# A change to a kernel

A Trainium2 kernel in raw Bass. Each change is traced through the code before it is run; then its result is given, and at the end why.

## The inputs

From the reference program:

~~~python
D_MODEL = 1024
BATCH = 1
SEQ = 512
DEPTH = 2
CHUNK = 64
MEM_LEN = 256
SGU_BLOCK = 128
A_GROUPS = 4
A_WIDTH = D_MODEL // 2
A_GROUP_DIM = A_WIDTH // A_GROUPS
POOL_WINDOWS = (2, 4, 8, 16)
B_WIDTH = D_MODEL // 2
B_GROUP_DIM = B_WIDTH // len(POOL_WINDOWS)
C_WIDTH = D_MODEL
CONV_K = 3
XATTN_HEADS = 4
XATTN_HEAD_DIM = D_MODEL // XATTN_HEADS
D_FF = ((8 * D_MODEL // 3 + 127) // 128) * 128
FFN_CONV_K = 3
LN_EPS = 1e-5
DEEPNORM_ALPHA = (2 * DEPTH) ** 0.25
DEEPNORM_BETA = (8 * DEPTH) ** -0.25
N_EVEN = (DEPTH + 1) // 2
N_ODD = DEPTH // 2
DEPTH_2 = 1
HEAD_DIM = 64
D_RWKV = 512
D_ATT = 512
D_MIX = D_RWKV + D_ATT
N_RWKV_HEADS = D_RWKV // HEAD_DIM
N_ATT_HEADS = D_ATT // HEAD_DIM
LORA_W = 64
LORA_A = 64
N_LEFT_CHUNKS = 8
BAND = (N_LEFT_CHUNKS + 1) * CHUNK
REL_CLIP = 128
N_REL = CHUNK + REL_CLIP
RMS_EPS = 1e-6
GN_EPS = 64e-5
D_SHIFT = 4 * D_RWKV + LORA_W + LORA_A
D_IN = D_SHIFT + 4 * D_ATT
_drawn_inputs = setup_inputs
def setup_inputs(seed=0):
    out = dict(first_inputs(seed))
    for name, value in second_inputs(seed + 1).items():
        if name != "x":
            out[name + "_2"] = value
    return out
def setup_inputs(seed=0):
    import zlib
    import numpy as np
    out = dict(_drawn_inputs(seed))
    spreads = {}
    factors = {'sgu_ln_g': 7.416,
     'sgu_ln_b': 8.0,
     'sgu_b': 2.964,
     'ffn_conv_b': 8.0,
     'b_ada_2': 4.616,
     'w2_2': 5.457,
     'k_k_2': 39.01,
     'k_a_2': 6.187,
     'lnx_g_2': 4.535,
     'lnx_b_2': 26.996,
     'q_norm_g_2': 8.0,
     'k_norm_g_2': 8.0,
     'rel_bias_2': 6.832}
    for name, (base, spread) in spreads.items():
        noise = np.random.default_rng([zlib.crc32(name.encode()), seed]).standard_normal(out[name].shape)
        drawn = base * np.exp(spread * noise) if base else spread * noise
        out[name] = jnp.asarray(drawn.astype(out[name].dtype))
    for name, factor in factors.items():
        out[name] = (out[name] * factor).astype(out[name].dtype)
    return out
~~~

## The kernel

This version passes the check below. Parts that the changes do not touch are left out, as marked.

~~~python
from contextlib import ExitStack
import concourse.bass as bass
from concourse import mybir
F = mybir.dt.float32
FR = mybir.dt.float32r
ALU = mybir.AluOpType
ACT = mybir.ActivationFunctionType
AX = mybir.AxisListType
P = 128
D = 1024
T = 512
DFF = 2816
ALPHA = 4.0 ** 0.25
NR = 4
NH = 5
# ... lines 16 to 27 left out
        self.sem, self.step, self.engine, self.latest = sem, step, engine, latest
        self.counted, self.values, self.n = counted, {}, 0
    def up(self, *names):
        self.n += self.step
        for name in names:
            self.values[name] = self.n
        self.latest[self.engine] = (self.sem, self.n)
        return self.sem, self.step
    def at(self, name):
        return self.sem, 1 if self.counted is None else self.counted[name]
# ... lines 38 to 40 left out
        self.idle, self.holder, self.place, self.former = list(range(8)), {}, {}, {}
# ... lines 42 to 45 left out
    def back(self, *names):
        self.idle += [self.place[name] for name in names]
    def tile(self, name):
        return self.tiles[self.place[name]]
# ... lines 50 to 54 left out
    def empties(self, name, sig, *events):
        got = sig.up(*events)
        self.values[name] = (sig.sem, sig.n)
        return got
def build(nc, I, out):
    with ExitStack() as ctx:
        def sb(name, shape, dt=F):
            return ctx.enter_context(nc.sbuf_tensor(name, shape, dt))
# ... lines 63 to 68 stand in the diff
        CST = sb("CST", [P, 144])
        VEC = sb("VEC", [P, 384])
        SM = sb("SM", [P, 256])
        with ExitStack() as operands:
            XH, XL = [operands.enter_context(nc.sbuf_tensor(name, [P, 8, T], FR)) for name in ("XH", "XL")]
            WH, WL = [[operands.enter_context(nc.sbuf_tensor(f"{name}{i}", [P, 2, 512], FR)) for i in range(NH)]
                      for name in ("WH", "WL")]
            MH, ML = [operands.enter_context(nc.sbuf_tensor(name, [P, 8, 256], FR)) for name in ("MH", "ML")]
        YH, YL = sb("YH", [P, 8, T]), sb("YL", [P, 8, T])
        VH, VL = [[sb(f"{name}{i}", [P, 2, 512]) for i in range(NH)] for name in ("VH", "VL")]
        LAST = sb("LAST", [P, 4096])
        PS = [ctx.enter_context(nc.psum_tensor(f"ps{i}", [P, 512], F)) for i in range(8)]
        d_x = nc.dram_tensor("spill_x", (P, 4096), F, kind="Internal").ap()
        d_g = nc.dram_tensor("spill_g", (P, 2048), F, kind="Internal").ap()
# ... lines 83 to 88 stand in the diff
                sems[name] = ctx.enter_context(nc.semaphore(name))
            return sems[name]
        blank, counted = Blank(), None
        for engines in (None, nc):
            latest, sigs = {}, {}
            def sig(name, engine, step=1):
                if name not in sigs:
# ... lines 96 to 103 stand in the diff
                counted = ({k: s.values for k, s in sigs.items()}, ps.values)
            else:
                block = ctx.enter_context(nc.Block())
                block.tensor(runs[0])
                block.vector(runs[1])
# ... lines 109 to 116 stand in the diff
    stats = SM[:, 64:112].rearrange("p (t j s) -> p t j s", t=4, j=2)
    mv = SM[:, 112:120].rearrange("p (t s) -> p t s", s=2)
    vr, rs = SM[:, 120:124], SM[:, 124:128]
    def big(off, n, a=None):
        v = BIG[:, off:off + n]
        return v if a is None else v.rearrange("p (a b) -> p a b", a=a)
    def late(off, n, a=None):
        v = LATE[:, off:off + n] if off < 4096 else LAST[:, off - 4096:off - 4096 + n]
        return v if a is None else v.rearrange("p (a b) -> p a b", a=a)
# ... lines 126 to 132 left out
    chunks, first = [], {}
    def w_cols(w, k0, pieces):
        v = w[k0:k0 + 256, :].rearrange("(k p) n -> p k n", p=P)
        at, got = 0, []
# ... lines 137 to 141 left out
        first[stage] = len(chunks)
# ... lines 143 to 145 left out
        first[stage] = len(chunks)
# ... lines 147 to 157 left out
    def pair(q):
        return min(2, 11 - 2 * q)
    def w_fast(l):
        first["ffn", l] = len(chunks)
        w = I["ffn_w_down"][l]
# ... lines 163 to 177 stand in the diff
            for b, c0 in enumerate((512, 1024, 0)):
# ... lines 179 to 231 left out
    gemm, turn = sig("gemm", "PE"), sig("turn", "PE")
    x_hi, x_lo = sig("x_hi", "A"), sig("x_lo", "V")
# ... lines 234 to 237 left out
    rel_in, rel_out, early_in = [sig(n, "dma", 16) for n in ("rel_in", "rel_out", "early_in")]
    ada_in = [sig(f"ada_in{i}", "dma", 16) for i in range(4)]
    kv_out = sig("kv_out", "A")
    start_v = sig("start_v", "V")
    ln_v, ln_g = sig("ln_v", "V"), sig("ln_g", "G")
    mix_pe, mix_a, mix_v, mix_g = sig("mix_pe", "PE"), sig("mix_a", "A"), sig("mix_v", "V"), sig("mix_g", "G")
    xa_pe, xa_a, xa_v = sig("xa_pe", "PE"), sig("xa_a", "A"), sig("xa_v", "V")
# ... lines 245 to 253 stand in the diff
            i = made["hi"]
            w = chunks[i][1]
            e.wait_ge(*w_in[raw_of[i]].at(i))
            if before(half_of, i) is not None:
                e.wait_ge(*gemm.at(("used", before(half_of, i))))
            if half_of[i] > 2 and i >= n_out2:
                e.wait_ge(*x_lo.at(("y2", 7)))
            e.activation(halves_of(i)[0][:, :, 0:w], raw(i)[:, :, 0:w], ACT.Copy).then_inc(*w_hi.up(i))
            made["hi"] += 1
    def lo_to(e, n):
        while made["lo"] < min(n, n_chunks):
# ... lines 265 to 268 left out
            e.tensor_tensor(wl[:, :, 0:w], raw(i)[:, :, 0:w], wh[:, :, 0:w].bitcast(F),
                            ALU.subtract).then_inc(*w_lo.up(i))
            made["lo"] += 1
    def load_to(e, n):
        while made["w"] < min(n, n_chunks):
            i = made["w"]
# ... lines 275 to 282 stand in the diff
                else:
                    to = raw(i)[:, at[0]:at[1], 0:w] if type(at) is tuple else raw(i)[:, :, at:at + w]
                e.dma_start(to, src).then_inc(*w_in[raw_of[i]].up(i))
            made["w"] += 1
    def mm3(e, o, lh, ll, rh, rl, start, stop):
        e.matmul(o, lh, rh, start=start, stop=False)
        e.matmul(o, lh, rl, start=False, stop=False)
        return e.matmul(o, ll, rh, start=False, stop=stop)
    def xa_x(kt, t):
        return XH[:, kt, 128 * t:128 * t + 128], XL[:, kt, 128 * t:128 * t + 128]
    def gemm_t(e, stage, nm, ntok=T, side=None, ready=None, order=(0, 1, 2, 3)):
        i0 = first[stage]
        bs = [ps.take((stage, m)) for m in range(nm)]
        for c in range(4):
            i = i0 + c
            wh, wl = halves_of(i)
            e.wait_ge(*w_lo.at(i))
            for m in range(nm):
                if c == 0:
                    for w in ps.vacant((stage, m)):
                        e.wait_ge(*w)
                for k in range(2):
                    kt = 2 * c + k
                    if ready and m == 0:
                        e.wait_ge(*ready(kt))
                    ms = slice(128 * m, 128 * m + 128)
                    r = mm3(e, bs[m][:, 0:ntok], wh[:, k, ms], wl[:, k, ms], XH[:, kt, 0:ntok], XL[:, kt, 0:ntok],
                            kt == 0, kt == 7)
                    if kt == 7:
                        r.then_inc(*gemm.up((stage, m), *[("used", i)] * (m == nm - 1)))
                    elif m == nm - 1 and k == 1:
                        r.then_inc(*gemm.up(("used", i)))
                if side and m == 1:
                    side()
            if side:
                side()
        ps.back(*[(stage, m) for m in order[:nm]])
    def gemm_c(e, stage, nm, side=None, per=2, each=iter(())):
# ... lines 321 to 368 left out
    def keys_act(e, l, *parts):
        for n in parts:
            hi_to(e, first["kvk", l, n] + 1)
            e.wait_ge(*gemm.at(("kvk", l, n)))
            e.activation(KT[:, n, :], ps.tile(("kvk", l, n))[:, 0:256], ACT.Copy).then_inc(
# ... lines 374 to 382 stand in the diff
                *ps.empties(("kvv", l, n, t), kv_out, ("v", l, n, t)))
    def gemm_late(e, stage, nm, turned, order=(0, 1, 2, 3), fill=None):
        i0 = first[stage]
# ... lines 386 to 415 left out
        i0 = first[stage]
        bs = [ps.take((stage, t)) for t in range(nt)]
        cut = nc4 - 4 if final else nc4
        def part(c, t):
            i = i0 + c
            wh, wl = halves_of(i)
            if t == 0:
                e.wait_ge(*w_lo.at(i))
            if c == 0:
                for w in ps.vacant((stage, t)):
                    e.wait_ge(*w)
            for k in range(2):
                kt = 2 * c + k
                if ready and t == 0:
                    e.wait_ge(*ready(kt))
                xh, xl = xs(kt, t)
                r = mm3(e, bs[t][:, :], xh, xl, wh[:, k, :], wl[:, k, :], kt == 0, kt == 2 * nc4 - 1)
            if c == nc4 - 1:
                r.then_inc(*gemm.up((stage, t), *[("used", i)] * (t == nt - 1)))
            elif t == nt - 1:
                r.then_inc(*gemm.up(("used", i)))
# ... lines 437 to 450 left out
    def turn_pe(e, n, t, src=None, halves=(0, 1)):
# ... lines 452 to 460 left out
    def turn_act(e, n, t, hi=XH, halves=(0, 1)):
# ... lines 462 to 465 left out
    def turn_dve(e, n, t, hi=XH, lo=XL, halves=(0, 1)):
# ... lines 467 to 472 left out
    KT, VT = late(0, 2048, 8), late(2048, 2048, 2)
# ... lines 474 to 543 left out
        e.tensor_copy(rp[:, 319:384], rp[:, 318:319].broadcast_to([8, 65])).then_inc(*start_v.up("rel"))
# ... lines 545 to 547 left out
        at = {
            "fcw0": I["ffn_conv_w"][0].rearrange("k (m c) -> (k m) c", c=P),
            "fcw1": I["ffn_conv_w"][1].rearrange("k (m c) -> (k m) c", c=P),
            "ccw": I["c_conv_w"][0].rearrange("k (m c) -> (k m) c", c=P),
            "fcb0": wide(I["ffn_conv_b"][0:1]), "fcb1": wide(I["ffn_conv_b"][1:2]),
            "rk": I["r_k_2"][0].rearrange("(a b) c -> a (b c)", b=2),
        }
        for name, src in (("psc", "pool_scale"), ("mu", "mu_shift_2"), ("w0", "w0_2"), ("a0", "a0_2"), ("kk", "k_k_2"),
                          ("ka", "k_a_2"), ("lxg", "lnx_g_2"), ("lxb", "lnx_b_2"), ("ng", "norm_g_2"), ("c", "c_2"),
                          ("ba", "b_ada_2")):
            at[name] = wide(I[src])
        got = []
# ... lines 560 to 577 left out
        for dst, src in vec_rows():
# ... lines 579 to 770 left out
    def ab_pool(e):
# ... lines 772 to 778 left out
        e.dma_start(lb, I["sgu_ln_b"][0].partition_broadcast(P)).then_inc(*mixw_in.up("mixw"))
# ... lines 780 to 785 stand in the diff
    def c_pe(e, turned):
# ... lines 787 to 812 left out
    def c_dve(e, turned):
# ... lines 814 to 842 left out
        for j in range(8):
            e.wait_ge(*x_hi.at(("c", j)))
# ... lines 845 to 851 stand in the diff
        if l == 0:
# ... lines 853 to 871 left out
        def turns(h):
            for mt in range(2):
                b = ps.take(("pt", l, h, mt))
                for w in ps.vacant(("pt", l, h, mt)):
                    e.wait_ge(*w)
                e.wait_ge(*xa_v.at(("p", l, h)))
                for t in range(4):
                    r = e.transpose(b[:, 128 * t:128 * t + 128], Pm[h % 3][:, t, 128 * mt:128 * mt + 128], ident)
                r.then_inc(*xa_pe.up(("pt", l, h, mt)))
                ps.back(("pt", l, h, mt))
        def values(h):
            for d in range(2):
                b = ps.take(("pv", l, h, d))
# ... lines 885 to 894 stand in the diff
        scores(1)
# ... lines 896 to 905 left out
    def cross_act(e, l, turned):
# ... lines 907 to 924 left out
        def scores(h):
            i = h % 3
            for tp in range(2):
# ... lines 928 to 931 left out
                for t in (2 * tp, 2 * tp + 1):
                    r = e.activation(Pm[i][:, t, :], v[:, t % 2, :], ACT.Exp, scale=0.0625, bias=mx[:, i, t:t + 1],
                                     accum_out=sm[:, i, t:t + 1])
                    if t % 2:
                        r.then_inc(*ps.empties(("s", l, h, tp), xa_a, ("e", l, h, tp)))
                    else:
                        r.then_inc(*xa_a.up())
        def turns(h):
            for mt in range(2):
# ... lines 941 to 959 stand in the diff
            if h < 3:
# ... lines 961 to 966 stand in the diff
        for b in range(2):
            lo_to(e, first["q", l, b] + 4 + NH)
        def scores(h):
# ... lines 970 to 982 left out
            for t in range(4):
                e.tensor_scalar(Pm[i][:, t, :], Pm[i][:, t, :], sm[:, i, t:t + 1], None,
                                ALU.mult).then_inc(*xa_v.up(("p", l, h)))
        def values(h):
            for d in range(2):
# ... lines 988 to 999 stand in the diff
    acc, one = SCR[:, 2056:2568], SM[:, 56:57]
# ... lines 1001 to 1053 left out
    hT = big(0, 11264, 22)
    gp = [SCR[:, 514 * i:514 * i + 514] for i in range(2)]
    gc = [SCR[:, 1028 + 512 * i:1540 + 512 * i] for i in range(2)]
    def up_pe(e, l, turned):
        side = side_slots(ada_step_pe(e)) if l else None
        if l == 0:
# ... lines 1060 to 1066 stand in the diff
            hi_to(e, first["kvk", 1, 1] + 1)
        turn_act(e, turned, 2)
        turn_act(e, turned, 3)
# ... lines 1070 to 1078 stand in the diff
                gelu_act(e, l, nb, i)
# ... lines 1080 to 1093 stand in the diff
        e.wait_ge(*ffn_v.at(("edge", l, i)))
        if nb:
            e.wait_ge(*ffn_v.at(("h", l, j - 2)))
        e.activation(gp[i][:, 2:514], ps.tile(key)[:, :], ACT.Copy).then_inc(*ps.empties(key, ffn_a, ("g", l, j)))
# ... lines 1098 to 1101 left out
    def up_dve(e, l, turned):
        side = side_slots(ada_step_dve(e))
        for i in range(2):
            e.wait_ge(*xa_a.at(("e", l, 3, 1)))
            e.memset(gp[i][:, 0:2], 0.0).then_inc(*ffn_v.up(("edge", l, i)))
        if l == 0:
            lo_to(e, first["kvk", 1, 1] + 1)
# ... lines 1109 to 1118 stand in the diff
                if l:
                    side()
            if nb < 10:
                lo_to(e, first["up", l, nb] + 4 + NH)
                for i in range(2):
# ... lines 1124 to 1135 stand in the diff
        j, c, g = 2 * nb + i, gc[i], gp[i]
        e.wait_ge(*ffn_a.at(("g", l, j)))
        e.tensor_scalar(c, g[:, 2:514], vec(f"fcw{l}", 44 + j), None, ALU.mult).then_inc(*ffn_v.up())
        e.wait_ge(*latest["V"])
# ... lines 1140 to 1144 left out
    def gated_dve(e, l, nb, i):
        j = 2 * nb + i
        e.wait_ge(*ffn_a.at(("gelu", l, j)))
        e.tensor_tensor(hT[:, j, :], gc[i], ps.tile((("up", l, nb), i))[:, :], ALU.mult).then_inc(
# ... lines 1149 to 1166 stand in the diff
        if name == "A":
            return hT[:, k, :]
        if name == "B":
            return ring[k % 2]
# ... lines 1171 to 1177 stand in the diff
        if name in "AB":
            return x
        if name in "CD":
            return x[:, 0:256 * pair(k)].rearrange("p (k n) -> p k n", n=256)
# ... lines 1182 to 1286 stand in the diff
            return mm3(e, ps.tile(key)[:, :], xh, xl, wh[:, k, :], wl[:, k, :], start, stop)
        for s, (name, k) in enumerate(ITEMS[0:22]):
            e.wait_ge(*w_lo.at(i0 + s))
# ... lines 1290 to 1342 left out
        for u in range(2):
            for q in range(2, 6):
                last(q, u)
# ... lines 1346 to 1368 stand in the diff
        for t in range(2):
# ... lines 1370 to 1380 left out
    def down_dve(e, l):
        n, i0 = ("ffn", l), first["ffn", l]
        limit = n_in2 if l else n_chunks
        def x(t, j):
            return XR[:, t, 512 * j:512 * j + 512]
        def stats_of(t, j):
            e.bn_stats(stats[:, t, j, :], x(t, j)).then_inc(*ln_v.up((n, t, j, "stats")))
        def scaled(t, j, src):
            return e.scalar_tensor_tensor(out=x(t, j), in0=x(t, j), scalar=ALPHA, in1=src, op0=ALU.mult, op1=ALU.add)
        def add(p, t, j):
            key = ("down", l, p, t % 2)
            e.tensor_tensor(x(t, j), x(t, j), ps.tile(key)[:, :], ALU.add).then_inc(*ps.empties(key, ln_v, (n, t, j)))
            e.wait_ge(*ln_v.at((n, t, j)))
        def row(t):
# ... lines 1395 to 1446 stand in the diff
            if l == 0 and t == 3:
# ... lines 1448 to 1467 left out
    s1, ss, rq = SM[:, 172:180], SM[:, 180:184], SM[:, 184:188]
# ... lines 1469 to 1491 left out
    B = [big(2048 * i, 2048) for i in range(6)]
    L = [late(2048 * i, 2048) for i in range(4)]
# ... lines 1494 to 1772 left out
    PER = {"r": 2, "v": 2}
# ... lines 1774 to 1788 left out
        runs = [run]
# ... lines 1790 to 1923 left out
    LW, TA, C = v4(B[0]), v4(B[1]), v4(B[2])
# ... lines 1925 to 2028 left out
        e.activation(B[2], B[2], ACT.Exp, scale=-1.0).then_inc(*pr_a.up("1/p"))
# ... lines 2030 to 2149 left out
    def b3(key, at=0, n=4):
# ... lines 2151 to 2167 left out
        turns, ka_at, nv_at = turns_of(t)
# ... lines 2169 to 2253 left out
        turns, ka_at, nv_at = turns_of(t)
# ... lines 2255 to 2277 left out
        turns, ka_at, nv_at = turns_of(t)
# ... lines 2279 to 2442 left out
                e.tensor_reduce(gm, y, AX.X, ALU.add).then_inc(*nm_v.up(("sum", t)))
# ... lines 2444 to 2548 left out
        runs = list(runs)
# ... lines 2550 to 2569 left out
        late = four_behind(att_pe_run(e))
# ... lines 2571 to 2583 left out
        late = four_behind(att_act_run(e))
# ... lines 2585 to 2602 left out
        late = four_behind(att_dve_run(e))
# ... lines 2604 to 2689 left out
    def gpsimd(e):
        e.memset(one, 1.0).then_inc(*ada_g.up("one"))
        start_pool(e)
        ab_pool(e)
# ... lines 2694 to 2701 stand in the diff
                for t in range(4):
# ... lines 2703 to 2705 left out
                k = l + (after == "mix")
# ... lines 2707 to 2712 stand in the diff
        start_sync(e)
# ... lines 2714 to 2717 left out
        for nb in range(1, 11):
# ... lines 2719 to 2771 left out
    arrays, I = {}, {}
# ... lines 2773 to 2777 left out
        I[name] = nc.dram_tensor(name, a.shape, _mybir.dt.from_np(a.dtype), kind="ExternalInput").ap()
# ... lines 2779 to 2782 left out
~~~

## The check

Each version is built for the chip and then run in the instruction-level simulator with its race detector on. The run must end, and the outputs must be finite and agree with the reference within bounds. A version can fail by a data race, a semaphore race, a deadlock, NaN or inf, wrong values, a read of memory that it has not written, or a refusal by the build. The simulator fills memory that was never written with NaN and refuses most reads of bytes that still belong to an earlier tile.

## Change 1, to the kernel above

~~~diff
--- before.py
+++ after.py
@@ -63,6 +63,9 @@
         XR = sb("XR", [P, 4, D])
         RAW = [sb(f"RAW{i}", [P, 2, 512]) for i in range(NR)]
         GB = sb("GB", [P, 2048])
+        with ExitStack() as rounded:
+            BIGR, LATER, SCRR = [rounded.enter_context(nc.sbuf_tensor(name, [P, n], FR))
+                                 for name, n in (("BIGR", 12288), ("LATER", 4096), ("SCRR", 3136))]
         BIG = sb("BIG", [P, 12288])
         LATE = sb("LATE", [P, 4096])
         SCR = sb("SCR", [P, 3136])
@@ -83,6 +86,7 @@
         d_b = nc.dram_tensor("spill_b", (P, 2048), F, kind="Internal").ap()
         d_rel = nc.dram_tensor("rel_padded", (8, 384), F, kind="Internal").ap()
         d_sum = [nc.dram_tensor(f"weight_sums{l}", (11, P, 4, 512), F, kind="Internal").ap() for l in range(2)]
+        d_tok = [nc.dram_tensor(f"token_sums{l}", (11, P, 768), F, kind="Internal").ap() for l in range(2)]
         sems = {}
         def semaphore(name):
             if name not in sems:
@@ -96,8 +100,8 @@
                     sigs[name] = Sig(semaphore(name), step, engine, latest, counted and counted[0][name])
                 return sigs[name]
             ps = Banks(PS, counted and counted[1])
-            runs = programs(nc, I, out, sig, ps, latest, XR, XH, XL, RAW, WH, WL, VH, VL, MH, ML, GB, BIG, LATE, LAST, SCR,
-                            CST, VEC, SM, d_x, d_g, d_b, d_rel, d_sum)
+            runs = programs(nc, I, out, sig, ps, latest, XR, XH, XL, RAW, WH, WL, VH, VL, MH, ML, GB, BIG, BIGR, LATE, LATER, LAST, SCR, SCRR,
+                            CST, VEC, SM, d_x, d_g, d_b, d_rel, d_sum, d_tok)
             if engines is None:
                 for run in runs:
                     run(blank)
@@ -109,8 +113,8 @@
                 block.scalar(runs[2])
                 block.gpsimd(runs[3])
                 block.sync(runs[4])
-def programs(nc, I, out, sig, ps, latest, XR, XH, XL, RAW, WH, WL, VH, VL, MH, ML, GB, BIG, LATE, LAST, SCR, CST,
-             VEC, SM, d_x, d_g, d_b, d_rel, d_sum):
+def programs(nc, I, out, sig, ps, latest, XR, XH, XL, RAW, WH, WL, VH, VL, MH, ML, GB, BIG, BIGR, LATE, LATER, LAST, SCR, SCRR, CST,
+             VEC, SM, d_x, d_g, d_b, d_rel, d_sum, d_tok):
     ident = CST[:, 0:128]
     invc = CST[:, 128:144]
     nhalf = SM[:, 0:32]
@@ -163,15 +167,15 @@
         for name, k in FAST:
             if name == "a":
                 chunks.append(([((0, 1), 512, w[128 * k:128 * k + 128, 0:512].unsqueeze(1)),
-                                ((1, 2), 512, d_sum[l][k][:, 1:2, :])], 512, (l, k)))
+                                ((1, 2), 512, d_sum[l][k][:, 2:3, :])], 512, ("t1", l, k)))
             if name == "b":
-                chunks.append(([((0, 1), 512, d_sum[l][k][:, 0:1, :]), ((1, 2), 512, d_sum[l][k][:, 3:4, :])], 512, (l, k)))
+                chunks.append(([((0, 2), 512, d_sum[l][k][:, 0:2, :])], 512, ("t3", l, k)))
             if name == "c":
                 chunks.append(([((0, 2), 512, w[1408 + 128 * k:1536 + 128 * k, :].rearrange("p (k n) -> p k n", k=2))],
                                512, None))
             if name == "e":
                 v = d_sum[l][2 * k:2 * k + pair(k)]
-                chunks.append(([((0, pair(k)), 512, v[:, :, 2, :].rearrange("k p n -> p k n"))], 512, (l, 2 * k + pair(k) - 1)))
+                chunks.append(([((0, pair(k)), 512, v[:, :, 3, :].rearrange("k p n -> p k n"))], 512, ("t4", l, 2 * k + pair(k) - 1)))
     w_keys(0, 0, 1, 2, 3, 4, 5, 6)
     for l in range(2):
         if l == 0:
@@ -245,9 +249,9 @@
     ffn_a, ffn_v = sig("ffn_a", "A"), sig("ffn_v", "V")
     ada_pe, ada_v, ada_g = sig("ada_pe", "PE"), sig("ada_v", "V"), sig("ada_g", "G")
     c_a = sig("c_act", "A")
-    sum_in, sum_out = [[sig(f"sum_{n}{h}", "dma", 16) for h in range(2)] for n in ("in", "out")]
-    sum_g, dn_g, dn_a = sig("sum_g", "G"), sig("dn_g", "G"), sig("dn_a", "A")
-    x_lo_g = sig("x_lo_g", "G")
+    sum_in = {name: [sig(f"sum_{name}{g}", "dma", 16) for g in range(2)] for name in ("t1", "t2", "t3", "t4")}
+    tok_out, tok_in = sig("tok_out", "dma", 16), [sig(f"tok_in{i}", "dma", 16) for i in range(2)]
+    dn_a = sig("dn_a", "A")
     made = {"hi": 0, "lo": 0, "w": 0}
     def hi_to(e, n):
         while made["hi"] < min(n, n_chunks):
@@ -275,8 +279,9 @@
             if before(raw_of, i) is not None:
                 e.wait_ge(*w_lo.at(before(raw_of, i)))
             if chunks[i][2] is not None:
-                for h in range(2):
-                    e.wait_ge(*sum_out[h].at(chunks[i][2]))
+                what, l, k = chunks[i][2]
+                for name in (("t2", "t3") if what == "t3" else (what,)):
+                    e.wait_ge(*sum_in[name][k // 6].at(l))
             for at, w, src in chunks[i][0]:
                 if at is None:
                     to = columns(raw(i), w)
@@ -374,9 +379,6 @@
                 *ps.empties(("kvk", l, n), kv_out, ("k", l, n)))
     def values_act(e, l, n):
         hi_to(e, first["kvv", l, n] + 2)
-        if (l, n) == (1, 0):
-            for h in range(2):
-                e.wait_ge(*sum_out[h].at((0, 10)))
         for t in range(2):
             e.wait_ge(*gemm.at(("kvv", l, n, t)))
             e.activation(VT[:, t, 256 * n:256 * n + 256], ps.tile(("kvv", l, n, t))[:, 0:256], ACT.Copy).then_inc(
@@ -780,6 +782,7 @@
         e.memset(xb[:, :, 0:16], 0.0).then_inc(*mix_g.up())
         e.memset(pp[0][:, 0:16], 0.0).then_inc(*mix_g.up())
         e.memset(pp[1][:, 0:16], 0.0).then_inc(*mix_g.up("edges"))
+        sums_pool(e, 0, 0)
         for t in range(4):
             norm_pool(e, "sgu", t)
     ch, cv = big(0, 4112, 8), big(4112, 4096, 8)
@@ -845,7 +848,9 @@
             e.tensor_tensor(XL[:, j, :], cv[:, j, :], XH[:, j, :].bitcast(F), ALU.subtract).then_inc(*x_lo.up(("c", j)))
     qT = big(0, 4096, 8)
     Pm = [big(4096 + 1024 * i, 1024, 4) for i in range(3)]
-    PT = [big(7168 + 1024 * i, 1024, 2) for i in range(2)]
+    PTh, PTl = [[v.rearrange("p (a b) -> p a b", a=2) for v in pair]
+                for pair in ((BIGR[:, 7168:8192], BIGR[:, 8192:9216]), (BIGR[:, 11264:12288], SCRR[:, 2048:3072]))]
+    Vh, Vl = [v.rearrange("p (a b) -> p a b", a=2) for v in (BIGR[:, 9216:11264], SCRR[:, 0:2048])]
     mx = SM[:, 32:44].rearrange("p (i t) -> p i t", i=3)
     sm = SM[:, 44:56].rearrange("p (i t) -> p i t", i=3)
     def cross_pe(e, l, turned):
@@ -885,10 +890,11 @@
                 for w in ps.vacant(("pv", l, h, d)):
                     e.wait_ge(*w)
                 for mt in range(2):
-                    e.wait_ge(*xa_a.at(("pt", l, h, mt)))
-                    e.wait_ge(*kv_out.at(("v", l, h, 1)))
-                    r = e.matmul(b[:, :], VT[:, mt, 256 * h + 128 * d:256 * h + 128 * d + 128], PT[h % 2][:, mt, :],
-                                 start=mt == 0, stop=mt == 1)
+                    e.wait_ge(*xa_v.at(("ptl", l, h, mt)))
+                    e.wait_ge(*xa_v.at(("vl", l, h)))
+                    c = slice(256 * h + 128 * d, 256 * h + 128 * d + 128)
+                    r = mm3(e, b[:, :], Vh[:, mt, c], Vl[:, mt, c],
+                            PTh[h % 2][:, mt, :], PTl[h % 2][:, mt, :], mt == 0, mt == 1)
                 r.then_inc(*xa_pe.up(("pv", l, h, d)))
                 ps.back(("pv", l, h, d))
         scores(0)
@@ -941,19 +947,27 @@
                 e.wait_ge(*xa_pe.at(("pt", l, h, mt)))
                 if h >= 2:
                     e.wait_ge(*xa_pe.at(("pv", l, h - 2, 1)))
-                e.activation(PT[h % 2][:, mt, :], ps.tile(("pt", l, h, mt))[:, :], ACT.Copy).then_inc(
-                    *ps.empties(("pt", l, h, mt), xa_a, ("pt", l, h, mt)))
+                e.activation(PTh[h % 2][:, mt, :], ps.tile(("pt", l, h, mt))[:, :], ACT.Copy).then_inc(
+                    *xa_a.up(("pt", l, h, mt)))
+        def memory(h):
+            c = slice(256 * h, 256 * h + 256)
+            e.wait_ge(*kv_out.at(("v", l, h, 1)))
+            e.activation(Vh[:, :, c], VT[:, :, c], ACT.Copy).then_inc(*xa_a.up(("vh", l, h)))
         def values(h):
             for d in range(2):
                 e.wait_ge(*xa_pe.at(("pv", l, h, d)))
                 e.activation(XH[:, 2 * h + d, :], ps.tile(("pv", l, h, d))[:, :], ACT.Copy).then_inc(
                     *x_hi.up(("xa", l, 2 * h + d)))
         scores(0)
+        memory(0)
         scores(1)
+        memory(1)
         scores(2)
         turns(0)
         values_act(e, l, 3)
         turns(1)
+        memory(2)
+        memory(3)
         values(0)
         scores(3)
         for h in range(1, 4):
@@ -961,6 +975,8 @@
                 turns(h + 1)
             values(h)
     def cross_dve(e, l, turned):
+        if l == 0:
+            e.wait_ge(*rel_out.at("rel"))
         lo_to(e, first["kvk", l, 6 if l else 7] + 1)
         turn_dve(e, turned, 2)
         turn_dve(e, turned, 3)
@@ -988,12 +1004,29 @@
                 e.wait_ge(*x_hi.at(("xa", l, 2 * h + d)))
                 e.tensor_tensor(XL[:, 2 * h + d, :], ps.tile(("pv", l, h, d))[:, :], XH[:, 2 * h + d, :].bitcast(F),
                                 ALU.subtract).then_inc(*ps.empties(("pv", l, h, d), x_lo, ("xa", l, 2 * h + d)))
+        def memory(h):
+            c = slice(256 * h, 256 * h + 256)
+            e.wait_ge(*xa_a.at(("vh", l, h)))
+            e.tensor_tensor(Vl[:, :, c], VT[:, :, c], Vh[:, :, c].bitcast(F), ALU.subtract).then_inc(*xa_v.up(("vl", l, h)))
+        def turns(h):
+            for mt in range(2):
+                e.wait_ge(*xa_a.at(("pt", l, h, mt)))
+                e.tensor_tensor(PTl[h % 2][:, mt, :], ps.tile(("pt", l, h, mt))[:, :], PTh[h % 2][:, mt, :].bitcast(F),
+                                ALU.subtract).then_inc(*ps.empties(("pt", l, h, mt), xa_v, ("ptl", l, h, mt)))
         scores(0)
+        memory(0)
         scores(1)
+        memory(1)
         scores(2)
+        turns(0)
+        turns(1)
         values(0)
+        memory(2)
+        memory(3)
         scores(3)
         for h in range(1, 4):
+            if h < 3:
+                turns(h + 1)
             values(h)
     mod = SM[:, 148:172]
     ada = [late(1024 * i, 1024, 2) for i in range(4)]
@@ -1060,7 +1093,7 @@
             keys_pe(e, 1, 0)
         gemm_late(e, ("up", l, 0), 4, turned, (2, 0, 3, 1), None if l else lambda: keys_pe(e, 1, 1))
         for nb in range(1, 11):
-            gemm_t(e, ("up", l, nb), 4, side=side, order=(2, 0, 3, 1))
+            gemm_t(e, ("up", l, nb), 4, side=side, order=(2, 0, 3, 1) if nb < 10 else (2, 3))
     def up_act(e, l, turned):
         if l == 0:
             keys_act(e, 1, 0)
@@ -1070,9 +1103,9 @@
         if l == 0:
             keys_act(e, 1, 1)
         for nb in range(10):
-            if (l, nb) == (1, 9):
-                item_hi(e, 1, 0)
-                item_hi(e, 1, 1)
+            if nb == 9:
+                item_hi(e, l, 0)
+                item_hi(e, l, 1)
             hi_to(e, first["up", l, nb] + 4 + NH)
             for i in range(2):
                 gate_act(e, l, nb, i)
@@ -1080,14 +1113,10 @@
         hi_to(e, first["up", l, 10] + 3 + NH)
         for i in range(2):
             gate_act(e, l, 10, i)
-            item_hi(e, l, i if l == 0 else 2 + i)
+            item_hi(e, l, 2 + i)
         hi_to(e, first["up", l, 10] + 4 + NH)
         gelu_act(e, l, 10, 0)
-        if l == 0:
-            item_hi(e, 0, 2)
         gelu_act(e, l, 10, 1)
-        if l == 0:
-            item_hi(e, 0, 3)
     def gate_act(e, l, nb, i):
         j, key = 2 * nb + i, (("up", l, nb), 2 + i)
         e.wait_ge(*gemm.at(key))
@@ -1109,10 +1138,14 @@
         turn_dve(e, turned, 2)
         turn_dve(e, turned, 3)
         for nb in range(11):
-            if (l, nb) == (1, 9):
-                item_lo(e, 1, 0)
-                item_lo(e, 1, 1)
+            if nb == 9:
+                item_lo(e, l, 0)
+                item_lo(e, l, 1)
+            if nb > 6:
+                token_sums(e, l, 2 * nb - 13)
             for c in range(4 if nb else 0):
+                if nb > 5 and c == 2:
+                    token_sums(e, l, 2 * nb - 12)
                 if l:
                     side()
                 lo_to(e, first["up", l, nb] + min(c + 1, 3 if nb == 10 else 4) + NH)
@@ -1124,12 +1157,10 @@
                     conv_dve(e, l, nb, i)
                     gated_dve(e, l, nb, i)
         conv_dve(e, l, 10, 0)
-        if l == 0:
-            item_lo(e, 0, 0)
+        item_lo(e, l, 2)
         conv_dve(e, l, 10, 1)
+        item_lo(e, l, 3)
         gated_dve(e, l, 10, 0)
-        if l == 0:
-            item_lo(e, 0, 1)
         gated_dve(e, l, 10, 1)
         lo_to(e, first["up", l, 10] + 4 + NH)
     def conv_dve(e, l, nb, i):
@@ -1149,18 +1180,68 @@
             *ps.empties((("up", l, nb), i), ffn_v, ("h", l, j)))
     ITEMS = [(name.upper(), k) for name, k in FAST if name in "ab"]
     ITEMS += [(name, q) for q in range(6) for name in "CD"] + [("E", q) for q in range(6)]
-    on_pool = ("B", "D")
     ring = [big(11264 + 512 * i, 512) for i in range(2)]
+    LOADED = [("B", k) for k in range(11)] + [("D", q) for q in range(6)]
     U = [SCR[:, 1028 + 512 * u:1540 + 512 * u] for u in range(2)]
+    Y = [SCR[:, 512 * u:512 * u + 512] for u in range(2)]
+    def token_place(l):
+        return (late(1536, 512), late(2816, 256)) if l == 0 else (late(5120, 512), late(5632, 256))
+    def token_sums(e, l, k):
+        pair_of, last = token_place(l)
+        s3, s2 = pair_of[:, 0:256], pair_of[:, 256:512]
+        a11, a21, a12, a22 = hT[:, k, 0:256], hT[:, k, 256:512], hT[:, 11 + k, 0:256], hT[:, 11 + k, 256:512]
+        if k:
+            e.wait_ge(*tok_out.at((l, k - 1)))
+        elif l == 0:
+            e.wait_ge(*xa_pe.at(("pv", 0, 3, 1)))
+        else:
+            e.wait_ge(*gemm.at(("kvv", 1, 3, 1)))
+        e.wait_ge(*ffn_v.at(("h", l, 11 + k)))
+        e.tensor_tensor(s3, a11, a21, ALU.subtract).then_inc(*ffn_v.up())
+        e.wait_ge(*latest["V"])
+        e.tensor_tensor(a21, a21, a22, ALU.subtract).then_inc(*ffn_v.up(("s1", l, k)))
+        e.wait_ge(*latest["V"])
+        e.tensor_tensor(s2, a21, a11, ALU.subtract).then_inc(*ffn_v.up())
+        e.wait_ge(*latest["V"])
+        e.tensor_tensor(last, a12, s2, ALU.add).then_inc(*ffn_v.up(("s", l, k)))
+    def token_out(e, l, k):
+        pair_of, last = token_place(l)
+        e.wait_ge(*ffn_v.at(("s", l, k)))
+        e.dma_start(d_tok[l][k][:, 0:512], pair_of).then_inc(*tok_out.up())
+        e.dma_start(d_tok[l][k][:, 512:768], last).then_inc(*tok_out.up((l, k)))
+    def token_in(e, l, i):
+        name, k = LOADED[i]
+        if i >= 2:
+            e.wait_ge(*x_lo.at(("item", l, ITEMS.index(LOADED[i - 2]))))
+        elif l == 0:
+            e.wait_ge(*rel_out.at("rel"))
+            e.wait_ge(*xa_pe.at(("pv", 0, 3, 1)))
+        else:
+            e.wait_ge(*xa_pe.at(("pv", 1, 3, 1)))
+        if name == "B":
+            e.wait_ge(*tok_out.at((l, k)))
+            e.dma_start(ring[i % 2], d_tok[l][k][:, 0:512]).then_inc(*tok_in[i % 2].up((l, i)))
+        else:
+            e.wait_ge(*tok_out.at((l, 10)))
+            e.dma_start(ring[i % 2][:, 0:256 * pair(k)].rearrange("p (k n) -> p k n", n=256),
+                        d_tok[l][2 * k:2 * k + pair(k), :, 512:768].rearrange("k p n -> p k n")).then_inc(
+                *tok_in[i % 2].up((l, i)))
     def item_last(n):
         name, q = ITEMS[n]
         if name in "AB":
             return n
         return 22 + min(2 * q + 1, 10) if name in "CD" else 33 + q
+    RINGED = [n for kind in ("AB", "D", "E") for n in range(2, 40) if ITEMS[n][0] in kind]
     def item_home(l, n):
-        if l and n < 4:
-            return [x[:, 2 * n:2 * n + 2, :].rearrange("p a n -> p (a n)") for x in (MH, ML)]
-        s = (n - 4 * l) % 8
+        name, q = ITEMS[n]
+        if n < 2:
+            if l:
+                return [x[:, 2 * n:2 * n + 2, :].rearrange("p a n -> p (a n)") for x in (MH, ML)]
+            return [LATER[:, at:at + 512] for at in ((512, 1024), (2304, 3328))[n]]
+        if name == "C":
+            w = 256 * pair(q)
+            return [BIGR[:, 1024 * q + i * w:1024 * q + i * w + w] for i in range(2)]
+        s = RINGED.index(n) % 8
         return XH[:, s, :], XL[:, s, :]
     def item_from(n):
         name, k = ITEMS[n]
@@ -1171,7 +1252,7 @@
         if name == "C":
             return hT[:, 11 + 2 * k:11 + 2 * k + pair(k), 0:256]
         if name == "D":
-            return hT[:, 2 * k:2 * k + pair(k), 0:256]
+            return ring[(11 + k) % 2][:, 0:256 * pair(k)].rearrange("p (k n) -> p k n", n=256)
         return hT[:, 11 + 2 * k:11 + 2 * k + pair(k), 256:512].rearrange("p k (u n) -> p k u n", u=2)
     def item_view(n, x):
         name, k = ITEMS[n]
@@ -1182,105 +1263,79 @@
         return x.rearrange("p (u k n) -> p k u n", u=2, k=2)[:, 0:pair(k), :, :]
     def item_hi(e, l, n):
         name, k = ITEMS[n]
-        if l and n < 4:
-            for h in range(2):
-                e.wait_ge(*sum_out[h].at((1, 10)))
-        elif n < 8 + 4 * l:
+        if n < 2:
+            e.wait_ge(*(gemm.at(("kvv", 1, 3, 1)) if l else xa_pe.at(("pv", 0, 3, 1))))
+        elif name == "C":
+            for a in range(2 * k, 2 * k + pair(k)):
+                e.wait_ge(*x_lo.at(("item", l, ITEMS.index(("A", a)))))
+        elif RINGED.index(n) < 8:
             e.wait_ge(*gemm.at((("up", l, 10), 3)))
         else:
-            e.wait_ge(*gemm.at(("used", first["ffn", l] + item_last(n - 8))))
-        if name in "AB":
-            e.wait_ge(*dn_g.at(("s", l, k)))
-        elif name == "D":
-            e.wait_ge(*dn_g.at(("s4", l, 2 * k + pair(k) - 1)))
+            e.wait_ge(*gemm.at(("used", first["ffn", l] + item_last(RINGED[RINGED.index(n) - 8]))))
+        if name == "A":
+            e.wait_ge(*ffn_v.at(("s1", l, k)))
+        elif name in "BD":
+            i = LOADED.index((name, k))
+            e.wait_ge(*tok_in[i % 2].at((l, i)))
         else:
             e.wait_ge(*ffn_v.at(("h", l, 10 + 2 * k + pair(k))))
         e.activation(item_view(n, item_home(l, n)[0]), item_from(n), ACT.Copy).then_inc(*x_hi.up(("item", l, n)))
     def item_lo(e, l, n):
-        if ITEMS[n][0] in on_pool:
-            return
         e.wait_ge(*x_hi.at(("item", l, n)))
         hi, lo = item_home(l, n)
         e.tensor_tensor(item_view(n, lo), item_from(n), item_view(n, hi).bitcast(F), ALU.subtract).then_inc(
             *x_lo.up(("item", l, n)))
-    def item_lo_pool(e, l, n):
-        e.wait_ge(*x_hi.at(("item", l, n)))
-        hi, lo = item_home(l, n)
-        e.tensor_tensor(item_view(n, lo), item_from(n), item_view(n, hi).bitcast(F), ALU.subtract).then_inc(
-            *x_lo_g.up(("item", l, n)))
-    def sum_tile(l, h):
-        return LATE[:, 512 + 1024 * h:1536 + 1024 * h] if l == 0 else LAST[:, 1024 * h:1024 * h + 1024]
-    def sum_load(e, l, j):
-        k, h = j // 2, j % 2
-        if k:
-            e.wait_ge(*sum_out[h].at((l, k - 1)))
-        else:
-            e.wait_ge(*(gemm.at(("kvv", 1, 3, 1)) if l else xa_pe.at(("pv", 0, 3, 1))))
-        w = I["ffn_w_down"][l].rearrange("(i r) (j n) -> r i j n", i=2, j=2)
-        to = sum_tile(l, h).rearrange("p (i j n) -> p i j n", i=2, j=2)
-        for i in range(2):
-            e.dma_start(to[:, i, :, :], w[128 * k:128 * k + 128, i, :, 256 * h:256 * h + 256]).then_inc(*sum_in[h].up((l, k)))
-    def sums_pool(e, l):
-        sum_load(e, l, 0)
-        sum_load(e, l, 1)
-        for j in range(22):
-            k, h = j // 2, j % 2
-            x = sum_tile(l, h)
-            b11, b12, b21, b22 = [x[:, 256 * i:256 * i + 256] for i in range(4)]
-            e.wait_ge(*sum_in[h].at((l, k)))
-            e.tensor_tensor(b22, b22, b12, ALU.subtract).then_inc(*sum_g.up(("t3", l, j)))
-            e.tensor_tensor(b12, b12, b11, ALU.subtract).then_inc(*sum_g.up(("t1", l, j)))
-            e.wait_ge(*sum_g.at(("t3", l, j)))
-            e.tensor_tensor(b11, b11, b22, ALU.add).then_inc(*sum_g.up(("t2", l, j)))
-            e.wait_ge(*sum_g.at(("t2", l, j)))
-            e.tensor_tensor(b21, b21, b11, ALU.subtract).then_inc(*sum_g.up(("t4", l, j)))
-            e.wait_ge(*sum_g.at(("t4", l, j)))
-            e.dma_start(d_sum[l][k][:, :, 256 * h:256 * h + 256], x.rearrange("p (i n) -> p i n", i=4)).then_inc(
-                *sum_out[h].up((l, k)))
-            if 1 <= j < 21:
-                sum_load(e, l, j + 1)
+    def sums_pool(e, l, step):
+        w = I["ffn_w_down"][l]
+        place = {"t2": 0, "t3": 1, "t1": 2, "t4": 3}
+        def part(name, g):
+            return d_sum[l][6 * g:6 + 5 * g, :, place[name], :].rearrange("k p n -> p k n")
+        def block(r, c, g):
+            return w[1408 * r + 768 * g:1408 * r + 768 + 640 * g, 512 * c:512 * c + 512].rearrange("(k p) n -> p k n", p=P)
+        def copied(name, g, src):
+            e.dma_start(part(name, g), src).then_inc(*sum_in[name][g].up((l, "copy")))
+        def added(name, g, src):
+            e.wait_ge(*sum_in[name][g].at((l, "copy")))
+            e.dma_start(part(name, g), src, accum_op=ALU.add).then_inc(*sum_in[name][g].up(l))
+        for g in range(2):
+            if step == 0:
+                copied("t1", g, block(0, 1, g))
+                copied("t3", g, block(0, 1, g))
+            if step == 1:
+                added("t1", g, block(0, 0, g))
+                added("t3", g, block(1, 1, g))
+            if step == 2:
+                e.wait_ge(*sum_in["t3"][g].at(l))
+                copied("t2", g, part("t3", g))
+            if step == 3:
+                added("t2", g, block(0, 0, g))
+            if step == 4:
+                e.wait_ge(*sum_in["t2"][g].at(l))
+                copied("t4", g, part("t2", g))
+            if step == 5:
+                added("t4", g, block(1, 0, g))
+    def tokens_pool(e, l):
+        for k in range(9):
+            token_out(e, l, k)
+            if k > 1 and k < 4:
+                token_in(e, l, k - 2)
     def down_pool(e, l):
-        if l == 0:
-            e.wait_ge(*rel_out.at("rel"))
-        def rest(k):
-            n = ITEMS.index(("B", k))
-            item_lo_pool(e, l, n)
-            e.wait_ge(*(x_lo.at(("item", l, ITEMS.index(("A", k))))))
-            e.tensor_tensor(hT[:, k, 0:256], hT[:, 11 + k, 0:256], ring[k % 2][:, 256:512], ALU.subtract).then_inc(
-                *dn_g.up(("s4", l, k)))
-        for k in range(11):
-            a11, a21, a22 = hT[:, k, 0:256], hT[:, k, 256:512], hT[:, 11 + k, 256:512]
-            s3, s2 = ring[k % 2][:, 0:256], ring[k % 2][:, 256:512]
-            e.wait_ge(*ffn_v.at(("h", l, 11 + k)))
-            if k >= 2:
-                e.wait_ge(*dn_g.at(("s4", l, k - 2)))
-            e.tensor_tensor(s3, a11, a21, ALU.subtract).then_inc(*dn_g.up(("s3", l, k)))
-            e.wait_ge(*dn_g.at(("s3", l, k)))
-            e.tensor_tensor(a21, a21, a22, ALU.add).then_inc(*dn_g.up(("s1", l, k)))
-            e.wait_ge(*dn_g.at(("s1", l, k)))
-            e.tensor_tensor(s2, a21, a11, ALU.subtract).then_inc(*dn_g.up(("s", l, k)))
-            if k:
-                rest(k - 1)
-        rest(10)
-        for q in range(3):
-            item_lo_pool(e, l, 23 + 2 * q)
-        for u in range(2):
-            e.wait_ge(*ln_v.at((("ffn", l), "sum", u)))
-            for name, t, j in (("x12", u, 1), ("x21", 2 + u, 0), ("x22", 2 + u, 1)):
-                x = XR[:, t, 512 * j:512 * j + 512]
-                e.wait_ge(*ln_v.at((("ffn", l), "p7" if name == "x22" else name, u)))
-                e.tensor_tensor(x, x, U[u], ALU.add).then_inc(*dn_g.up((name, l, u)))
-        for q in range(3, 6):
-            item_lo_pool(e, l, 23 + 2 * q)
+        for i in range(2, 17):
+            token_in(e, l, i)
+            if i == 3:
+                token_out(e, l, 9)
+            if i == 7:
+                token_out(e, l, 10)
     def down_pe(e, l):
         n, i0 = ("ffn", l), first["ffn", l]
         if l == 0:
             values_pe(e, 1, 0)
+        ps.back((("up", l, 10), 0), (("up", l, 10), 1))
         def operand(m, at):
             hi, lo = item_home(l, m)
             return hi[:, at:at + 128], lo[:, at:at + 128]
         def ready(m):
-            e.wait_ge(*(x_lo_g if ITEMS[m][0] in on_pool else x_lo).at(("item", l, m)))
+            e.wait_ge(*x_lo.at(("item", l, m)))
         def product(key, m, at, i, k, start, stop):
             wh, wl = halves_of(i)
             xh, xl = operand(m, at)
@@ -1346,23 +1401,29 @@
                 if (u, q) in ((0, 5), (1, 3)):
                     behind(u)
         ps.back(*[("down", l, 4, u) for u in range(2)])
+    def items_at(s):
+        got = [s + 8] if s < 14 else []
+        got += [ITEMS.index(("C", q)) for q, at in enumerate((2, 6, 10, 13, 16, 18)) if at == s]
+        got += [ITEMS.index(("D", q)) for q in range(6) if 14 + q == s]
+        return got + [ITEMS.index(("E", q)) for q, at in enumerate((20, 21, 23, 25, 27, 29)) if at == s]
     def down_act(e, l):
         n, i0 = ("ffn", l), first["ffn", l]
         limit = n_in2 if l else n_chunks
         item_hi(e, l, 4)
         if l == 0:
             values_act(e, 1, 0)
-        item_hi(e, l, 5)
-        item_hi(e, l, 6)
-        for s in range(35):
+        for m in (5, 6, 7):
+            item_hi(e, l, m)
+        for s in range(33):
             if s == 20:
                 for u in range(2):
                     e.wait_ge(*gemm.at(("down", l, 1, u)))
                     e.activation(U[u], ps.tile(("down", l, 1, u))[:, :], ACT.Copy).then_inc(
                         *ps.empties(("down", l, 1, u), dn_a, ("u", l, u)))
             hi_to(e, min(i0 + s + 1 + NH, limit))
-            if s + 7 < 40:
-                item_hi(e, l, s + 7)
+            for m in items_at(s):
+                item_hi(e, l, m)
+        hi_to(e, min(i0 + 35 + NH, limit))
         if l == 0:
             rows_ln_act(e, n, i0 + 35)
             return
@@ -1395,52 +1456,62 @@
             u = t % 2
             if t < 2:
                 e.wait_ge(*gemm.at(("down", l, 2, u)))
+                e.wait_ge(*ln_v.at((n, "x11", u)))
                 add(2, t, 0)
                 stats_of(t, 0)
                 e.wait_ge(*gemm.at(("down", l, 3, u)))
-                e.wait_ge(*dn_g.at(("x12", l, u)))
+                e.wait_ge(*ln_v.at((n, "x12", u)))
                 add(3, t, 1)
                 stats_of(t, 1)
             else:
                 e.wait_ge(*gemm.at(("down", l, 4, u)))
-                e.wait_ge(*dn_g.at(("x21", l, u)))
+                e.wait_ge(*ln_v.at((n, "x21", u)))
                 add(4, t, 0)
                 stats_of(t, 0)
             norm_g_dve(e, XR[:, t, :], n, t, 2, GB[:, 0:1024], gb_in.at(n))
         def row_end(t):
             norm_b_dve(e, XR[:, t, :], n, t, GB[:, 1024:2048])
-        for m in (4, 5, 6):
+        for m in (4, 5, 6, 7):
             item_lo(e, l, m)
         for s in range(33):
-            if s == 20:
-                for u in range(2):
+            for u in range(2):
+                if s == 20:
                     e.wait_ge(*dn_a.at(("u", l, u)))
                     scaled(u, 0, U[u]).then_inc(*ln_v.up((n, "x11", u)))
-                for u in range(2):
-                    p5 = ps.tile(("down", l, 5, u))[:, :]
-                    e.wait_ge(*gemm.at(("down", l, 5, u)))
-                    scaled(u, 1, p5).then_inc(*ln_v.up((n, "x12", u)))
-                    scaled(2 + u, 1, p5).then_inc(*ps.empties(("down", l, 5, u), ln_v, (n, "x22", u)))
-            if s == 21:
-                for u in range(2):
+                if s == 21:
                     e.wait_ge(*gemm.at(("down", l, 6, u)))
                     e.wait_ge(*ln_v.at((n, "x11", u)))
                     e.tensor_tensor(U[u], U[u], ps.tile(("down", l, 6, u))[:, :], ALU.add).then_inc(
                         *ps.empties(("down", l, 6, u), ln_v, (n, "sum", u)))
-                for u in range(2):
-                    p7 = ps.tile(("down", l, 7, u))[:, :]
+                    e.wait_ge(*ln_v.at((n, "sum", u)))
+                    e.wait_ge(*gemm.at(("down", l, 5, u)))
+                    e.tensor_tensor(Y[u], ps.tile(("down", l, 5, u))[:, :], U[u], ALU.subtract).then_inc(
+                        *ps.empties(("down", l, 5, u), ln_v, (n, "y", u)))
+                if s == 22:
                     e.wait_ge(*gemm.at(("down", l, 7, u)))
-                    scaled(2 + u, 0, p7).then_inc(*ln_v.up((n, "x21", u)))
+                    scaled(2 + u, 0, ps.tile(("down", l, 7, u))[:, :]).then_inc(*ln_v.up((n, "ax21", u)))
+                if s == 23:
+                    e.wait_ge(*ln_v.at((n, "y", u)))
+                    scaled(u, 1, Y[u]).then_inc(*ln_v.up((n, "x12", u)))
+                if s == 24:
+                    scaled(2 + u, 1, Y[u]).then_inc(*ln_v.up((n, "ax22", u)))
+                if s == 25:
+                    e.wait_ge(*ln_v.at((n, "ax22", u)))
+                    e.tensor_tensor(x(2 + u, 1), x(2 + u, 1), ps.tile(("down", l, 7, u))[:, :], ALU.subtract).then_inc(
+                        *ps.empties(("down", l, 7, u), ln_v, (n, "x22", u)))
+                if s == 26:
+                    e.wait_ge(*ln_v.at((n, "ax21", u)))
+                    e.tensor_tensor(x(2 + u, 0), x(2 + u, 0), U[u], ALU.add).then_inc(*ln_v.up((n, "x21", u)))
+                if s == 28:
                     e.wait_ge(*ln_v.at((n, "x22", u)))
-                    e.tensor_tensor(x(2 + u, 1), x(2 + u, 1), p7, ALU.add).then_inc(
-                        *ps.empties(("down", l, 7, u), ln_v, (n, "p7", u)))
-            if s == 28:
-                for u in range(2):
-                    e.wait_ge(*dn_g.at(("x22", l, u)))
                     stats_of(2 + u, 1)
             lo_to(e, min(i0 + s + 1 + NH, limit))
-            if s + 7 < 40:
-                item_lo(e, l, s + 7)
+            if s == 1:
+                token_sums(e, l, 9)
+            if s == 5:
+                token_sums(e, l, 10)
+            for m in items_at(s):
+                item_lo(e, l, m)
         for t in range(4):
             if l == 0 and t == 2:
                 turn_dve(e, n, 0)
@@ -2694,8 +2765,13 @@
         for l in range(2):
             for name, after, g, b in (("mix", "xa", "ln_xa_g", "ln_xa_b"), ("xa", "ffn", "ln_ffn_g", "ln_ffn_b"),
                                       ("ffn", "mix", "ln_mix_g", "ln_mix_b")):
+                if name == "mix":
+                    sums_pool(e, l, 1)
+                if name == "xa":
+                    sums_pool(e, l, 3)
                 if name == "ffn":
-                    sums_pool(e, l)
+                    sums_pool(e, l, 5)
+                    tokens_pool(e, l)
                     down_pool(e, l)
                 if (name, l) == ("ffn", 1):
                     early_pool(e)
@@ -2707,6 +2783,12 @@
                 if k < 2:
                     e.wait_ge(*ln_v.at(((name, l), 3)))
                     load_gb(e, (after, k), I[g][k], I[b][k])
+                if name == "mix":
+                    sums_pool(e, l, 2)
+                if name == "xa":
+                    sums_pool(e, l, 4)
+                if (name, l) == ("ffn", 0):
+                    sums_pool(e, 1, 0)
         second_pool(e)
     def sync(e):
         ahead = NH + NR
~~~

### Trace

1. The diff, in order.
- `build`: BIGR, LATER and SCRR in float32r, opened and closed just before BIG, LATE and SCR; DRAM `d_tok`.
- FAST chunks: `d_sum` indices reordered, keys `("t1"|"t3"|"t4", l, k)`.
- Signals: `sum_in` by name and group, `tok_out`, `tok_in`; `load_to` waits on `sum_in`; `values_act` loses a wait.
- Cross attention: hi/lo splits PTh/PTl and Vh/Vl, with `mm3`.
- Up phase: bank return order, new item positions, `token_sums` on DVE.
- Down phase: new homes, rings, Pool DMAs and combination of products.
- Pool schedule: `sums_pool` steps 0 to 5.

2. Aliases. The new tensors have BIG, LATE and SCR sizes (12288, 4096, 3136) in the same order and are released before those are allocated, as XH/YH are. SBUF does not grow. Split pieces are written through float32r names and read back by `.bitcast(F)`.

3. Is the new algebra right, since the DMA can only add? With t1=b11+b12, t3=b12+b22, t2=t3+b11, t4=t2+b21, and s1=a21-a22, s2=s1-a11, s3=a11-a21, last=a12+s2, negate b12, b21, a12 and a22 in the former formulas. t1, t4 and the fourth sum change sign, as does column 2 of the result.
- U=P1+P6, c21=U+P7+P4, c12=P5-U+last·b22, c22=P5-U-P7.
- The code has `Y = P5 - U`, x12 = αx+Y then `add(3, ...)`, x22 = αx+Y-p7, x21 = αx+p7+U then `add(4, ...)`.

They match. Places are t2:0, t3:1, t1:2, t4:3. Chunk "b" reads 0:2 in the old order (t2, then t3), "a" reads 2, "e" reads 3.

4. DRAM sums. Group 0 holds k 0..5 (rows 0:768), group 1 holds k 6..10 (768:1408); `k // 6` agrees and no pair straddles. Each `added` waits for its copy, step 2 waits for t3, step 4 for t2, and chunk "t3" waits for both t2 and t3. Values on one semaphore are 16, 32, 48, 64. Can the layer 1 copy meet the layer 0 wait for 32? Step 0 of layer 1 follows Pool's `ln_v.at((("ffn", 0), 3))`, which depends on the loads that waited. Accumulation is on the GpSimd queue, which the Trainium skill requires (DMA page), and its warning about an accumulate beside another write of the same bytes is met by the copy wait.

5. Cross attention, layer 0. Pm ends at 7168; PTh is 7168:9216, Vh 9216:11264, PTl[0] 11264:12288; SCR holds Vl 0:2048 and PTl[1] 2048:3072. DVE waits `rel_out` before writing. For h=2, ACT waits for pv(0,1) before PTh[0]; DVE follows that ACT write, so PTl[0] is also free. The bank is emptied by DVE after ACT read it, so the two readers do not overlap. PE waits "ptl" and "vl", which imply the hi halves. Order on ACT: `values_act(e, l, 3)` precedes `memory(3)`; DVE `turns(0)`, `turns(1)` match ACT. PE's lines 896 to 905 are left out.

6. Does the up phase overwrite Vl in SCR too early? The gp memset waits only for "e", but DVE has passed `values(3)`, which waits for `x_hi`, which follows pv(3,1). PE has therefore finished reading Vl. hT writes are covered the same way.

7. Token sums. At nb=6, c=2: k=0 needs h 11, written at nb=5. At nb=7: k=1 (h 12) and k=2 (h 13). At nb=10: k=7 and 8 (h 18, 19). k=9 and 10 run at s=1 and s=5. Each waits for `tok_out` k-1 before rewriting the tile. `tok_out` rises 32 per k; the next pair of DMAs is issued after "s", k, whose sums waited for the previous 32, so no two k share a count. Every dependent DVE instruction waits on `latest["V"]`.

8. Pool loads. k=2 issues token_in 0, k=3 issues 1, then outs to 8. `token_in(2)` waits x_lo of B0. Taking items alternating in pairs, A0, A1, B0, B1 and so on (FAST itself is left out), B0 is made after the first conv of block 10 and B1 after the second conv. Out 9 needs sum 9 at s=1; B4 is item 10, handled at s=2 after that sum. Out 10 follows token_in 7, which needs B5 (item 11, s=3), and sum 10 is at s=5; B8 is item 18, s=10. D0 (i=11) uses ring[1] after B9 (s=11) and is taken at s=14. No cycle appears.

9. Homes. RINGED has 20+6+6 entries. Item s+8 has index s+6, so at s=2 item 10 waits for chunk 2. D q at 14+q waits chunk 14+q. E0..E5 at 20,21,23,25,27,29 wait for chunks 20,21,23,25,27,29. All are at or before the chunk whose weights that step has already made. C q=0 at s=2 writes hT[0:2], after x_lo of A0 and A1, and B and D now read the ring; q=5 uses 5120:5632, one row.

10. Layer 0 homes in LATE are 512:1536, 2304:2816, 3328:3840; token tiles 1536:2048, 2816:3072. Keys 0 and 1 of layer 1 write 0:512, and values 0 writes 2048:2304 and 3072:3328. They are disjoint, so removing the `sum_out` wait is sound. Layer 1 uses MH/ML after kvv(1,3,1) and LAST 1024:1792, inside the region formerly used.

11. Banks. up 10 returns banks 2 and 3 at once, and 0 and 1 in `down_pe` after `values_pe`; six idle banks cover values, and gated_dve empties the last two. At s=21 `Y` needs down 5 and 6, complete by chunk 21. Each DVE operation has at most one PSUM input. U is summed only after "x11"; x12, x21 and x22 waits are on `ln_v`.

12. No fault follows from the printed lines. The riskiest access is the C home over hT while A rows are still being split; `x_lo.at(("item", l, ITEMS.index(("A", a))))` closes it. Residual doubt lies in omitted layer 0 uses of SCR and BIG. The forecast is a pass.

Verdict before the run: it passes the check (chance of passing: 77 in 100).

### Result

The version passed the check. It also gave the right result on a Trainium2 chip.

## Why change 1 passed

A near version deadlocked:

~~~text
DeadlockException: Deadlock detected!
simulate(): machine quiescent with 41 timeline(s) still parked — deadlock:
  core 0 I-11960: parked on SemWait { wait: SyncWait { sync_type: semaphore, id: 152, ant_name: Some("tok_out"), wait_mode: sem_ge_imm, wait_value: Some(64), wait_reg: None }, receive_overhead_ns: 11 }
  core 0 I-15277: parked on SemWait { wait: SyncWait { sync_type: semaphore, id: 139, ant_name: Some("ffn_v"), wait_mode: sem_ge_imm, wait_value: Some(73), wait_reg: None }, receive_overhead_ns: 8 }
[cut]
~~~

From that version to this one:

~~~diff
--- before.py
+++ after.py
@@ -1142,9 +1142,9 @@
                 item_lo(e, l, 0)
                 item_lo(e, l, 1)
-            if nb > 5:
-                token_sums(e, l, 2 * nb - 12)
+            if nb > 6:
+                token_sums(e, l, 2 * nb - 13)
             for c in range(4 if nb else 0):
-                if nb > 6 and c == 2:
-                    token_sums(e, l, 2 * nb - 13)
+                if nb > 5 and c == 2:
+                    token_sums(e, l, 2 * nb - 12)
                 if l:
                     side()
@@ -1321,11 +1321,10 @@
                 token_in(e, l, k - 2)
     def down_pool(e, l):
-        token_out(e, l, 9)
-        for i in range(2, 9):
+        for i in range(2, 17):
             token_in(e, l, i)
-            if i == 2:
+            if i == 3:
+                token_out(e, l, 9)
+            if i == 7:
                 token_out(e, l, 10)
-        for i in range(9, 17):
-            token_in(e, l, i)
     def down_pe(e, l):
         n, i0 = ("ffn", l), first["ffn", l]
~~~

The easiest place to break is the order in which DVE makes the token sums and Pool sends them. `token_sums` for `k` starts with `e.wait_ge(*tok_out.at((l, k - 1)))`, and `tokens_pool` sends in rising `k`, so DVE must also make the sums in rising `k`. That rule comes from the code. Here `token_sums(e, l, 2 * nb - 13)` stands at the top of block `nb` and `token_sums(e, l, 2 * nb - 12)` at `c == 2`: block 6 gives 0, block 7 gives 1 then 2.

The near version put the even one first. In block 7 DVE reached `k` = 2 before 1 and waited for `tok_out` of `k` = 1. At 32 per `k` that is 64, the printed wait value. Pool could not send 1, since DVE had not made it. The `ffn_v` wait for 73 likely belongs to an engine stalled behind DVE; its place in the count needs left-out lines.

A later cycle also lay in the near version, never reached in that run: `token_out(e, l, 9)` stood before `token_in(e, l, 2)`. If A and B alternate in pairs in the left-out `FAST`, B2 is item 6, split in `for m in (4, 5, 6, 7):`, before the sum at `s == 1`. Sending 10 before load 3 (B3, item 7) would have blocked likewise. Here both loads precede `if i == 3:`.

The trace in hindsight. The forecast was right. Steps 7 and 8 decided it. Step 7 gives the working order, 0 in block 6 and then 1 and 2 in block 7, with 32 on `tok_out` per `k`. Step 8 traces outs 9 and 10 against items 10, 11 and 18, but skips B2 and B3, items 6 and 7, whose loads must precede out 9. Step 12 names the C home as the riskiest access, not this order. Step 5 left PE's lines unseen, step 8 assumed alternating pairs of A and B, and step 12 left early uses of SCR and BIG open; the simulator pass settles these for the checker, and the chip run gave the right result.

To carry over. When a producer reuses one tile and waits for the previous index to be sent, list its call order and the sender's order index by index, including loads that the producer needs before its next sum.
